# A change to a kernel

A Trainium2 kernel in Tile for eight cores. Each change is traced through the code before it is run; then its result is given, and at the end why.

## The inputs

From the reference program:

~~~python
D_MODEL = 1024
BATCH = 1
SEQ = 512
DEPTH = 1
D_MIX = D_MODEL
CONV_W = D_MIX // 4
LRU_W = (D_MIX - CONV_W) // 2
GLA_V = D_MIX - CONV_W - LRU_W
CONV_K = 31
LRU_CONV_K = 4
LRU_BLOCKS = 6
LRU_BW = LRU_W // LRU_BLOCKS
LRU_C = 8.0
GLA_HEADS = 4
GLA_DV = GLA_V // GLA_HEADS
GLA_DK = GLA_DV // 2
GLA_RANK = 16
GLA_TAU = 16.0
GLA_CHUNK = 64
IN_WIDTH = 2 * CONV_W + 2 * LRU_W + 2 * GLA_HEADS * GLA_DK + GLA_V + GLA_RANK + GLA_V
N_GROUPS = 4
EXPERTS_PER_GROUP = 4
TOP_K = 2
D_EXPERT = D_MODEL // 2
EPS = 1e-6
kernel_name = "hybrid_conv_rglru_gla_hmoe_adaln"
~~~

The reference program's inputs, by name, type and shape, before any split over the cores:

~~~text
x: bfloat16 [1, 512, 1024]
c: bfloat16 [1, 1024]
w_ada: bfloat16 [1, 1024, 6144]
b_ada: bfloat16 [1, 6144]
g_mix: bfloat16 [1, 1024]
w_in: bfloat16 [1, 1024, 2448]
conv_dw_w: bfloat16 [1, 31, 256]
conv_dw_b: bfloat16 [1, 256]
conv_ln_g: bfloat16 [1, 256]
conv_ln_b: bfloat16 [1, 256]
lru_conv_w: bfloat16 [1, 4, 384]
lru_conv_b: bfloat16 [1, 384]
lru_w_a: bfloat16 [1, 6, 64, 64]
lru_b_a: bfloat16 [1, 384]
lru_w_i: bfloat16 [1, 6, 64, 64]
lru_b_i: bfloat16 [1, 384]
lru_lam: bfloat16 [1, 384]
gla_w_gate: bfloat16 [1, 16, 192]
gla_b_gate: bfloat16 [1, 192]
gla_norm_g: bfloat16 [1, 384]
w_out: bfloat16 [1, 1024, 1024]
g_ffn: bfloat16 [1, 1024]
w_route_group: bfloat16 [1, 1024, 4]
b_route_group: bfloat16 [1, 4]
w_route_expert: bfloat16 [1, 4, 1024, 4]
b_route_expert: bfloat16 [1, 4, 4]
w_gate: bfloat16 [1, 4, 4, 1024, 512]
w_up: bfloat16 [1, 4, 4, 1024, 512]
w_down: bfloat16 [1, 4, 4, 512, 1024]
g_final: bfloat16 [1024]
~~~

## The kernel

This version passes the check below.

~~~python
from contextlib import ExitStack
import ml_dtypes
import numpy as np
from concourse import bass, mybir
from concourse.expressions import smin
BF = mybir.dt.bfloat16
F32 = mybir.dt.float32
F16 = mybir.dt.float16
ACT = mybir.ActivationFunctionType
ALU = mybir.AluOpType
AX = mybir.AxisListType
ET = mybir.EngineType
A8 = ("core_a", "core_b", "hbm")
RG = [list(range(8))]
EPS = 1e-6
NLE = "natural_log_exp_and_others"
EXO = "exp_and_others"
def input_shard_spec():
    exp = (None, ("core_a", "core_b"), "hbm", None, None)
    return {
        "w_ada": (None, A8, None),
        "c": (None, A8),
        "w_gate": exp,
        "w_up": exp,
        "w_down": exp,
    }
def _consts():
    p = np.arange(128)
    ident = (p[:, None] == p[None, :]).astype(np.float32)
    upper = (p[:, None] < p[None, :]).astype(np.float32)
    iota = np.broadcast_to(p[None, :], (128, 128)).astype(np.float32)
    tri = (p[:, None] <= p[None, :]).astype(np.float32)
    chm = ((p[:, None] % 32) == np.arange(32)[None, :]).astype(np.float32)
    sel = np.zeros((128, 4, 64), np.float32)
    for a in range(4):
        for q in range(128):
            sel[q, a, a * 16 + q % 16] = 1.0
    pair = (p[:, None] // 32 == p[None, :] // 32).astype(np.float32)
    rest = np.concatenate([upper, iota, tri, chm, sel.reshape(128, 256), pair], axis=1)
    return ident.astype(ml_dtypes.bfloat16), rest.astype(ml_dtypes.bfloat16)
def kernel(tc, ins, outs):
    nc = tc.nc
    V, S, G, T, SP = nc.vector, nc.scalar, nc.gpsimd, nc.tensor, nc.sync
    out = outs[0]
    c_id, c_rest = _consts()
    ident_d = nc.inline_tensor(c_id, name="kc_ident")
    rest_d = nc.inline_tensor(c_rest, name="kc_rest")
    def act(o, i, f, **kw):
        return S.activation(out=o, in_=i, func=f, **kw)
    def ts(eng, o, i, s1, s2, op0, op1=None, **kw):
        if op1 is None:
            return eng.tensor_scalar(out=o, in0=i, scalar1=s1, scalar2=None, op0=op0, **kw)
        return eng.tensor_scalar(out=o, in0=i, scalar1=s1, scalar2=s2, op0=op0, op1=op1, **kw)
    def stt(o, i, s, i1, op0, op1, **kw):
        return V.scalar_tensor_tensor(out=o, in0=i, scalar=s, in1=i1, op0=op0, op1=op1, **kw)
    def tt(eng, o, a, b, op):
        return eng.tensor_tensor(out=o, in0=a, in1=b, op=op)
    def exchange(o, i, stream=None, **kw):
        with tc.collective(replica_groups=RG, shared_outs=[o], sems=1, stream=stream) as cc:
            (sem,) = cc.sems
            inc = cc.remote_dma_broadcast_einops(o, i, remote_sem=sem, **kw)
            cc.wait_inc(sem, inc, acquire=[o])
    A2A = dict(rearrange="R (a p) S f -> S (R p) a f", sizes=dict(p=16))
    es = ExitStack()
    with es:
        sb = es.enter_context(tc.sbuf_pool(name="sb", bufs=1))
        es.enter_context(tc.manual_schedule(engines={ET.PE, ET.Activation, ET.DVE, ET.SP, ET.Pool}))
        def tl(shape, dt, name):
            return sb.tile(shape, dt, name=name)
        es0 = ExitStack()
        p0 = es0.enter_context(tc.sbuf_pool(name="ph0", bufs=1))
        def t0(shape, dt, name):
            return p0.tile(shape, dt, name=name)
        ps1 = ExitStack()
        pp = ps1.enter_context(tc.psum_pool(name="pp1", bufs=1, reuse_waits="tile"))
        def pt(shape, dt, tag, bufs=1):
            return pp.tile(shape, dt, name=tag, tag=tag, bufs=bufs)
        ccol = tl([128, 1], BF, "ccol")
        G.dma_start(out=ccol[:], in_=ins["c"][0].rearrange("(p o) -> p o", o=1))
        S.preload_act_table_set(NLE)
        wa = tl([128, 6144], BF, "wa")
        wad = ins["w_ada"][0]
        ident = tl([128, 128], BF, "ident")
        S.dma_start(out=ident[:], in_=ident_d[:])
        x_sb = t0([128, 4, 1024], BF, "x_sb")
        xd = ins["x"][0]
        for j in range(2):
            SP.dma_start(out=wa[:, 1024 * j:1024 * j + 1024], in_=wad[:, 1024 * j:1024 * j + 1024])
        for a in range(4):
            SP.dma_start(out=x_sb[:, a, :], in_=xd[a * 128:(a + 1) * 128, :])
        rows2 = tl([56, 128], BF, "rows2")
        S.dma_start(out=rows2[0:48, :], in_=ins["b_ada"][0].rearrange("(j p) -> j p", p=128))
        S.dma_start(out=rows2[48:56, :], in_=ins["g_mix"][0].rearrange("(j p) -> j p", p=128))
        warm = tl([128, 512], BF, "warm")
        V.memset(warm[:], 0.0)
        kb = tl([128, 4], F32, "kb")
        for j, val in enumerate((1024 * EPS, 1e-18, 96 * EPS, EPS)):
            V.memset(kb[:, j:j + 1], val)
        onesf = tl([128, 128], F32, "onesf")
        V.memset(onesf[:], 1.0)
        onesb = tl([128, 128], BF, "onesb")
        V.memset(onesb[:], 1.0)
        wi = tl([128, 8, 432], BF, "wi")
        V.memset(wi[:, :, 240:256], 0.0)
        V.memset(wi[:, :, 176:192], 0.0)
        rows1 = tl([42, 64], BF, "rows1")
        V.memset(rows1[:], 0.0)
        wgz = tl([64, 48], BF, "wgz")
        V.memset(wgz[:], 0.0)
        def rsq(o, i, col, n):
            act(o, i, ACT.Ln, bias=kb[0:n, col:col + 1])
            act(o, o, ACT.Exp, scale=-0.5)
        def warmup(tag, n, bufs=1):
            pw_ = pt([128, 512], F32, tag, bufs)
            for j in range(n):
                T.matmul(pw_[:], warm[:, 0:128], warm[:], start=True, stop=True)
        warmup("pA", 9)
        bulk = []
        def load(o, i):
            d = SP.dma_start(out=o, in_=i)
            if len(bulk) >= 3:
                tc.add_manual_dep(d.ins, bulk[-3].ins.name,
                                  mybir.DependencyInfo(mybir.DependencyClass.Sync, mybir.DependencyReason.DATA),
                                  reason="bulk loads leave room for exchanges")
            bulk.append(d)
        gpid = G.partition_id()
        gblk = G.snap(smin(gpid, 5))
        ghead = G.snap(gpid // 2)
        G.dma_start(out=rows1[0:4, :], in_=ins["lru_conv_w"][0][:, bass.ds(gblk * 64, 64)])
        pid = SP.partition_id()
        blk = SP.snap(smin(pid, 5))
        head = SP.snap(pid // 2)
        wv = ins["w_in"][0].rearrange("(k p) c -> p k c", p=128)
        segs = [
            (0, 64, blk * 64 + 512), (64, 64, blk * 64 + 896),
            (256, 32, pid * 32), (288, 32, pid * 32 + 256), (320, 48, pid * 48 + 2064), (368, 16, None),
            (128, 48, head * 48 + 1280), (192, 48, head * 48 + 1472),
            (384, 48, pid * 48 + 1664),
        ]
        for o, w, src in segs:
            sl = slice(2048, 2064) if src is None else bass.ds(src, w)
            load(wi[:, :, o:o + w], wv[:, :, sl])
        lw = tl([64, 2, 64], BF, "lw")
        SP.dma_start(out=lw[:, 0, :], in_=ins["lru_w_a"][0][bass.ds(blk, 1), :, :].rearrange("b i j -> (b i) j"))
        SP.dma_start(out=lw[:, 1, :], in_=ins["lru_w_i"][0][bass.ds(blk, 1), :, :].rearrange("b i j -> (b i) j"))
        SP.dma_start(out=wgz[48:64, :], in_=ins["gla_w_gate"][0][:, bass.ds(head * 48, 48)])
        rows3 = tl([15, 128], BF, "rows3")
        SP.dma_start(out=rows3[12:15, :], in_=ins["gla_norm_g"][0].rearrange("(r a p) -> a r p", a=3, p=16))
        SP.dma_start(out=rows3[0:8, :], in_=ins["g_ffn"][0].rearrange("(j p) -> j p", p=128))
        SP.dma_start(out=rows3[8:10, :], in_=ins["conv_ln_g"][0].rearrange("(r a p) -> a r p", a=2, p=16))
        SP.dma_start(out=rows3[10:12, :], in_=ins["conv_ln_b"][0].rearrange("(r a p) -> a r p", a=2, p=16))
        rest = tl([128, 800], BF, "rest")
        SP.dma_start(out=rest[:], in_=rest_d[:])
        upper, iota, tri, chm = rest[:, 0:128], rest[:, 128:256], rest[:, 256:384], rest[:, 384:416]
        sel = rest[:, 416:672].rearrange("p (a m) -> p a m", a=4)
        pair = rest[:, 672:800]
        for j in range(2, 6):
            load(wa[:, 1024 * j:1024 * j + 1024], wad[:, 1024 * j:1024 * j + 1024])
        xo = tl([64, 1024], BF, "xo")
        load(xo[:], xd[bass.ds(pid * 64, 64), :])
        wr = tl([128, 8, 20], BF, "wr")
        load(wr[:, :, 0:4], ins["w_route_group"][0].rearrange("(k p) g -> p k g", p=128))
        for g in range(4):
            load(wr[:, :, 4 + 4 * g:8 + 4 * g],
                         ins["w_route_expert"][0, g].rearrange("(k p) e -> p k e", p=128))
        rb = tl([1, 20], BF, "rb")
        load(rb[:, 0:4], ins["b_route_group"][:, :])
        load(rb[:, 4:20], ins["b_route_expert"][:, :, :].rearrange("l g e -> l (g e)"))
        wo = tl([128, 9, 1024], BF, "wo")
        wod = ins["w_out"][0]
        for a in range(2):
            load(wo[:, a, :], wod[0:256, :].rearrange("(r a p) d -> a r p d", a=2, p=16)[a])
        for a in range(4):
            load(wo[0:96, 2 + a, :], wod[256:640, :].rearrange("(r a p) d -> a r p d", a=4, p=16)[a])
        for a in range(3):
            load(wo[:, 6 + a, :], wod[640:1024, :].rearrange("(r a p) d -> a r p d", a=3, p=16)[a])
        gfB = tl([64, 1024], BF, "gfB")
        load(gfB[:], ins["g_final"].rearrange("(o d) -> o d", o=1).to_broadcast([64, 1024]))
        wg = tl([128, 2, 8, 512], BF, "wg")
        wu = tl([128, 2, 8, 512], BF, "wu")
        wd = tl([128, 2, 4, 1024], BF, "wd")
        def load_expert(e):
            for w_, nm in ((wg, "w_gate"), (wu, "w_up")):
                for h in range(4):
                    load(w_[:, e, 2 * h:2 * h + 2, :],
                         ins[nm][0, 0, e].rearrange("(k p) f -> p k f", p=128)[:, 2 * h:2 * h + 2, :])
            for h in range(4):
                load(wd[:, e, h:h + 1, :],
                     ins["w_down"][0, 0, e].rearrange("(k p) f -> p k f", p=128)[:, h:h + 1, :])
        load_expert(0)
        cf = tl([128, 4], F32, "cf")
        cc2 = tl([128, 2], BF, "cc2")
        ts(V, cf[:, 0:1], ccol[:], -1.0, 80.0, ALU.mult, ALU.min)
        act(cf[:, 0:1], cf[:, 0:1], ACT.Exp)
        ts(V, cf[:, 1:2], cf[:, 0:1], 1.0, None, ALU.add)
        V.reciprocal(cf[:, 1:2], cf[:, 1:2])
        tt(V, cf[:, 2:3], cf[:, 1:2], ccol[:], ALU.mult)
        V.tensor_copy(cc2[:, 0:1], cf[:, 2:3])
        tt(V, cc2[:, 1:2], cf[:, 2:3], cc2[:, 0:1], ALU.subtract)
        identf = tl([128, 128], F32, "identf")
        part = tl([128, 48], F32, "part")
        pall1 = tl([128, 8, 16], F32, "pall1")
        pall2 = tl([128, 8, 32], F32, "pall2")
        modc = tl([128, 48], F32, "modc")
        pm = pt([128, 16, 2], F32, "pB")
        for j in range(16):
            T.matmul(pm[:, j, :], wa[:, j * 128:(j + 1) * 128], cc2[:], start=True, stop=True)
        warmup("pA", 3)
        V.tensor_reduce(out=part[:, 0:16], in_=pm[:], axis=AX.X, op=ALU.add)
        exchange(pall1[:], part[:, 0:16], stream="m1", repeat="R p f -> S p R f")
        cols2 = tl([128, 56], F32, "cols2")
        pc2 = pt([128, 56], BF, "pB")
        T.transpose(pc2[:], rows2[:], ident[0:56, 0:56])
        warmup("pA", 5)
        for j, nm in enumerate(["lru_conv_b", "lru_b_a", "lru_b_i", "lru_lam"]):
            G.dma_start(out=rows1[4 + j:5 + j, :], in_=ins[nm][:, bass.ds(gblk * 64, 64)])
        G.dma_start(out=rows1[8:9, 0:48], in_=ins["gla_b_gate"][:, bass.ds(ghead * 48, 48)])
        G.dma_start(out=rows1[9:10, 0:48], in_=ins["gla_norm_g"][:, bass.ds(gpid * 48, 48)])
        G.dma_start(out=rows1[10:41, 0:32], in_=ins["conv_dw_w"][0][:, bass.ds(gpid * 32, 32)])
        G.dma_start(out=rows1[41:42, 0:32], in_=ins["conv_dw_b"][:, bass.ds(gpid * 32, 32)])
        ss = tl([128, 4], F32, "ss")
        rinv = tl([128, 4], F32, "rinv")
        junk = t0([128, 1024], BF, "junk")
        junk2 = t0([128, 1024], BF, "junk2")
        dg = t0([128, 2, 4, 128], BF, "dg")
        def sqsum(eng, a):
            if eng is V:
                stt(junk2[:], x_sb[:, a, :], 1.0, x_sb[:, a, :], ALU.mult, ALU.mult, accum_out=ss[:, a:a + 1])
            else:
                act(junk[:], x_sb[:, a, :], ACT.Square, accum_out=ss[:, a:a + 1])
        def diags(b):
            for a in range(b, b + 2):
                stt(dg[:, 1, a, :], ident[:], rinv[:, a:a + 1], dg[:, 0, a, :], ALU.mult, ALU.subtract)
        sqsum(S, 0)
        sqsum(V, 1)
        sqsum(S, 2)
        V.tensor_copy(cols2[:], pc2[:])
        sqsum(V, 3)
        rsq(rinv[:, 0:2], ss[:, 0:2], 0, 128)
        for a in range(2):
            act(dg[:, 0, a, :], ident[:], ACT.Copy, scale=rinv[:, a:a + 1])
        rsq(rinv[:, 2:4], ss[:, 2:4], 0, 128)
        for a in range(2, 4):
            act(dg[:, 0, a, :], ident[:], ACT.Copy, scale=rinv[:, a:a + 1])
        diags(0)
        s1 = tl([128, 8], F32, "s1")
        V.tensor_reduce(out=modc[:, 0:16], in_=pall1[:].rearrange("p r f -> p f r"), axis=AX.X, op=ALU.add)
        tt(V, modc[:, 0:16], modc[:, 0:16], cols2[:, 0:16], ALU.add)
        stt(s1[:], modc[:, 8:16], 1.0, cols2[:, 48:56], ALU.add, ALU.mult)
        ts(V, s1[:], s1[:], 32.0, None, ALU.mult)
        diags(2)
        def xn_part(px, k, a):
            for j in range(2):
                T.matmul(px[:, a * 128:(a + 1) * 128], x_sb[:, a, k * 128:(k + 1) * 128], dg[:, j, a, :],
                         start=j == 0, stop=j == 1)
        xns = [pt([128, 512], F32, "xn", 4) for k in range(4)]
        xns += [pt([128, 512], F32, "pC"), pt([128, 512], F32, "pV")]
        for k in range(6):
            for a in range(2):
                xn_part(xns[k], k, a)
        for k in range(6):
            for a in range(2, 4):
                xn_part(xns[k], k, a)
        pc1 = pt([64, 42], BF, "pA")
        T.transpose(pc1[:], rows1[:], ident[0:42, 0:42])
        def xnorm(k):
            px = pt([128, 512], F32, "xn", 4)
            for a in range(4):
                xn_part(px, k, a)
            return px
        cols1 = tl([64, 42], F32, "cols1")
        pairf = tl([128, 128], F32, "pairf")
        upf = tl([128, 128], F32, "upf")
        hf = [t0([128, 512], F32, f"hf{i}") for i in range(4)]
        hh = tl([128, 8, 512], BF, "hh")
        hl = tl([128, 8, 512], BF, "hl")
        lruw = tl([64, 2, 64], F32, "lruw")
        wgf = tl([64, 48], F32, "wgf")
        hb = tl([128, 1], F32, "hb")
        sp4 = tl([64, 8], F32, "sp4")
        wcol = tl([128, 8], F32, "wcol")
        wdg = tl([128, 8, 32], F16, "wdg")
        def params():
            ts(V, hb[0:64, :], cols1[:, 5:6], 0.5, None, ALU.mult)
            ts(V, hb[64:128, :], cols1[:, 6:7], 0.5, None, ALU.mult)
            act(sp4[:, 0:1], cols1[:, 7:8], ACT.Abs)
            act(sp4[:, 1:2], sp4[:, 0:1], ACT.Exp, scale=-1.0)
            act(sp4[:, 2:3], sp4[:, 1:2], ACT.Ln, bias=1.0)
            ts(V, sp4[:, 3:4], cols1[:, 7:8], -1.0, 0.0, ALU.mult, ALU.max)
        def params2():
            tt(V, sp4[:, 3:4], sp4[:, 3:4], sp4[:, 2:3], ALU.add)
            ts(V, sp4[:, 7:8], cols1[:, 8:9], -1.0, None, ALU.mult)
            ts(V, sp4[:, 4:5], sp4[:, 3:4], 4.0, None, ALU.mult)
            ts(V, sp4[:, 5:6], sp4[:, 3:4], -4.0, None, ALU.mult)
            ts(V, sp4[:, 6:7], sp4[:, 3:4], -8.0, None, ALU.mult)
        def proj(dst, c0, k):
            for j, hx in enumerate((hh, hl)):
                T.matmul(dst[:], wi[:, k, c0:c0 + 128], hx[:, k, :], start=k == 0 and j == 0, stop=k == 7 and j == 1)
        LAG = 3
        for k in range(8):
            t = hf[k % 4]
            act(t[:], xns[k][:], ACT.Identity, scale=s1[:, k:k + 1], bias=modc[:, k:k + 1])
            (G if k % 4 else V).tensor_copy(hh[:, k, :], t[:])
            tt(V, hl[:, k, :], t[:], hh[:, k, :], ALU.subtract)
            if k + 6 < 8:
                xns.append(xnorm(k + 6))
            if k == 0:
                act(cols1[:], pc1[:], ACT.Copy)
                G.tensor_copy(identf[:], ident[:])
                pA = pt([128, 512], F32, "pA")
                pB = pt([128, 512], F32, "pB")
            if k == 4:
                pC = pt([128, 512], F32, "pC")
                pV = pt([128, 4, 48], F32, "pV")
            proj(pA, 0, k)
            if k >= 4:
                proj(pC, 256, k - 4)
        params()
        S.preload_act_table_set(EXO)
        G.tensor_copy(lruw[:], lw[:])
        G.tensor_copy(wgf[:], wgz[:])
        es0.close()
        es1 = ExitStack()
        p1 = es1.enter_context(tc.sbuf_pool(name="ph1", bufs=1, reuse_waits="tile"))
        def t1(shape, dt, name):
            return p1.tile(shape, dt, name=name)
        u4 = t1([128, 544], F16, "u4")
        G.memset(u4[:], 0.0)
        xb = t1([64, 512], F32, "xb")
        xb2 = t1([128, 512], F32, "xb2")
        ysq = t1([64, 512], F32, "ysq")
        qg = t1([64, 512], F32, "qg")
        ga = t1([48, 512], F32, "ga")
        gst = t1([48, 512], F32, "gst")
        def conv4(j):
            d = 3 - j
            stt(xb[:, d:512], pA[0:64, 0:512 - d], cols1[:, j:j + 1], xb[:, d:512], ALU.mult, ALU.add)
        def projv(a):
            for k in range(8):
                for j, hx in enumerate((hh, hl)):
                    T.matmul(pV[:, a, :], hx[:, k, a * 128:(a + 1) * 128], wi[:, k, 384:432],
                             start=k == 0 and j == 0, stop=k == 7 and j == 1)
        for k in range(4, 8):
            proj(pC, 256, k)
        for k in range(2):
            proj(pB, 128, k)
        act(xb[:], pA[0:64, :], ACT.Identity, scale=cols1[:, 3:4], bias=cols1[:, 4:5])
        for j in range(3):
            conv4(j)
        params2()
        act(qg[:], pC[64:128, :], ACT.Copy)
        tC = t1([112, 512], F32, "tC")
        act(tC[:], pC[0:112, :], ACT.Tanh, scale=0.5)
        act(ysq[:], pA[64:128, :], ACT.Square, scale=(0.7978845608028654 * 0.044715) ** 0.5)
        stt(ysq[:], ysq[:], 0.7978845608028654, pA[64:128, :], ALU.add, ALU.mult)
        G.tensor_copy(xb2[64:128, :], xb[:])
        G.memset(wcol[96:128, 7:8], 0.0)
        for i in range(4):
            n = 8 if i < 3 else 7
            ts(G, wcol[32 * i:32 * i + 32, 0:n],
               cols1[0:32, 10 + i:10 + i + 4 * (n - 1) + 1:4], 0.5, None, ALU.mult)
        for g in range(8):
            ts(G, wdg[:, g, :], chm, wcol[:, g:g + 1], None, ALU.mult)
        yth = ysq
        act(yth[:], ysq[:], ACT.Tanh)
        pR = pt([128, 512], F32, "xn", 4)
        T.matmul(pR[:], lruw[:].rearrange("p g c -> p (g c)"), xb[:], start=True, stop=True)
        pG = pt([48, 512], F32, "xn", 4)
        T.matmul(pG[:], wgf[:], qg[:], start=True, stop=True)
        stt(u4[0:32, 30:542], tC[32:64, :], 1.0, pC[0:32, :], ALU.add, ALU.mult)
        for i in range(1, 4):
            V.tensor_copy(u4[32 * i:32 * i + 32, 30 - i:542 - i], u4[0:32, 30:542])
        thr = t1([128, 512], F32, "thr")
        act(thr[:], pR[:], ACT.Tanh, scale=0.5, bias=hb[:])
        tv = t1([64, 512], F32, "tv")
        act(tv[:], thr[0:64, :], ACT.Tanh, scale=sp4[:, 4:5], bias=sp4[:, 4:5])
        av = t1([64, 512], F32, "av")
        act(av[:], thr[0:64, :], ACT.Exp, scale=sp4[:, 5:6], bias=sp4[:, 5:6])
        S.preload_act_table_set(NLE)
        ts(V, gst[:], pG[:], cols1[0:48, 8:9], 0.0, ALU.add, ALU.min)
        stt(ga[:], gst[:], 2.0, pG[:], ALU.mult, ALU.subtract)
        act(ga[:], ga[:], ACT.Exp, bias=sp4[0:48, 7:8])
        act(ga[:], ga[:], ACT.Ln, bias=1.0)
        for k in range(2, 4):
            proj(pB, 128, k)
        pcv = pt([32, 512], F32, "xn", 4)
        for g in range(8):
            T.matmul(pcv[:], wdg[:, g, :], u4[:, 4 * g:4 * g + 512], start=g == 0, stop=g == 7)
        for k in range(4, 8):
            proj(pB, 128, k)
        m1 = t1([64, 512], F32, "m1")
        tt(V, m1[:], av[:], av[:], ALU.mult)
        stt(m1[:], m1[:], 1.0, tv[:], ALU.add, ALU.mult)
        yv = ysq
        stt(yv[:], yth[:], 1.0, pA[64:128, :], ALU.add, ALU.mult)
        ixb = t1([64, 512], F32, "ixb")
        stt(ixb[:], thr[64:128, :], 1.0, xb2[64:128, :], ALU.add, ALU.mult)
        act(m1[:], m1[:], ACT.Ln, bias=kb[0:64, 1:2])
        act(m1[:], m1[:], ACT.Exp, scale=0.5)
        msgC = t1([32, 512], F32, "msgC")
        act(msgC[:], pcv[:], ACT.Identity, bias=cols1[0:32, 41:42])
        rcs = t1([128, 2, 2, 64], F32, "rcs")
        rc = rcs[:, 0]
        exchange(rc, msgC[:].rearrange("q (s t) -> q s t", s=8), stream="c", **A2A)
        gB = gst
        V.tensor_tensor_scan(out=gB[:], data0=gst[:], data1=ga[:], initial=0.0, op0=ALU.add, op1=ALU.subtract)
        mid = gB[:, 63:448:128]
        gd = t1([48, 4, 128], F32, "gd")
        tt(V, gd[:], gB[:].rearrange("p (n c) -> p n c", c=128), mid.unsqueeze(2).to_broadcast([48, 4, 128]), ALU.subtract)
        gf = t1([48, 3], F32, "gf")
        tt(V, gf[:], gB[:, 191:448:128], gB[:, 63:320:128], ALU.subtract)
        gd2 = gd[:].rearrange("p n c -> p (n c)")
        gc = ga
        act(gc[:], gd2, ACT.Exp, scale=1.0 / 16.0)
        gr = t1([48, 512], F32, "gr")
        act(gr[:], gd2, ACT.Exp, scale=-1.0 / 16.0)
        act(gf[:], gf[:], ACT.Exp, scale=1.0 / 16.0)
        tt(V, m1[:], m1[:], ixb[:], ALU.mult)
        qin = ga
        stt(qin[:], pB[0:48, :], 48.0 ** -0.5, gc[:], ALU.mult, ALU.mult)
        kin = gr
        tt(V, kin[:], pB[64:112, :], gr[:], ALU.mult)
        for a in range(4):
            projv(a)
        psc = pt([128, 4, 128], F32, "xn", 4)
        pkt = pt([128, 4, 48], F32, "xn", 4)
        for n in range(4):
            sl = slice(128 * n, 128 * n + 128)
            T.matmul(psc[:, n, :], kin[:, sl], qin[:, sl], start=True, stop=True)
        for n in range(3):
            T.transpose(pkt[:, n, :], kin[:, 128 * n:128 * n + 128], identf[0:48, 0:48])
        hv = m1
        V.tensor_tensor_scan(out=hv[:], data0=av[:], data1=m1[:], initial=0.0, op0=ALU.mult, op1=ALU.add)
        vt = t1([128, 4, 48], F32, "vt")
        act(vt[:], pV[:], ACT.Copy)
        sc = t1([128, 4, 128], F32, "sc")
        tt(V, sc[:], psc[:], tri.unsqueeze(1).to_broadcast([128, 4, 128]), ALU.mult)
        pm2 = pt([128, 32, 2], F32, "xn", 4)
        def modulate(j0, j1):
            for j in range(j0, j1):
                T.matmul(pm2[:, j, :], wa[:, (16 + j) * 128:(17 + j) * 128], cc2[:], start=True, stop=True)
        act(rcs[:, 1], rc, ACT.Square)
        kt = t1([128, 3, 48], F32, "kt")
        act(kt[:], pkt[:, 0:3, :], ACT.Copy)
        pln = pt([128, 2, 64], F32, "xn", 4)
        for a in range(2):
            T.matmul(pln[:], onesf[:], rcs[:, :, a, :], start=a == 0, stop=a == 1)
        pkv = pt([48, 3, 48], F32, "pB")
        for n in range(3):
            T.matmul(pkv[:, n, :], kt[:, n, :], vt[:, n, :], start=True, stop=True)
        kvg = t1([48, 3, 48], F32, "kvg")
        tt(V, kvg[:], pkv[:], gf[:].unsqueeze(2).to_broadcast([48, 3, 48]), ALU.mult)
        for n in range(1, 3):
            stt(kvg[:, n, :], kvg[:, n - 1, :], gf[:, n:n + 1], kvg[:, n, :], ALU.mult, ALU.add)
        msgL = t1([64, 512], F32, "msgL")
        stt(msgL[:], hv[:], 0.25, yv[:], ALU.mult, ALU.mult)
        rL = t1([128, 4, 64], F32, "rL")
        mu = t1([128, 64], F32, "mu")
        ts(V, mu[:], pln[:, 0, :], 1.0 / 256, None, ALU.mult)
        var = t1([128, 64], F32, "var")
        tt(V, var[:], mu[:], mu[:], ALU.mult)
        stt(var[:], pln[:, 1, :], 1.0 / 256, var[:], ALU.mult, ALU.subtract)
        rsq(var[:], var[:], 3, 128)
        tt(V, rc, rc, mu[:].unsqueeze(1).to_broadcast([128, 2, 64]), ALU.subtract)
        exchange(rL[:], msgL[:].rearrange("q (s t) -> q s t", s=8), stream="l", **A2A)
        ogv = t1([48, 512], F32, "ogv")
        stt(ogv[:], tC[64:112, :], 1.0, pC[64:112, :], ALU.add, ALU.mult)
        rO = t1([128, 3, 64], F32, "rO")
        exchange(rO[:], ogv[:].rearrange("q (s t) -> q s t", s=8), stream="o", **A2A)
        po = pt([48, 512], F32, "xn", 4)
        for n in range(4):
            T.matmul(po[:, 128 * n:128 * n + 128], vt[:, n, :], sc[:, n, :], start=n == 0, stop=False)
        for n in range(1, 4):
            sl = slice(128 * n, 128 * n + 128)
            T.matmul(po[:, sl], kvg[:, n - 1, :], qin[:, sl], start=False, stop=n == 3)
        msgG = t1([48, 512], F32, "msgG")
        act(msgG[:], po[:], ACT.Copy)
        rG = t1([128, 3, 64], F32, "rG")
        exchange(rG[:], msgG[:].rearrange("q (s t) -> q s t", s=8), stream="g", **A2A)
        G.tensor_copy(pairf[:], pair)
        G.tensor_copy(upf[:], upper)
        ones16 = tl([128, 128], F16, "ones16")
        G.memset(ones16[:], 1.0)
        wrf = tl([128, 8, 20], F32, "wrf")
        G.tensor_copy(wrf[:], wr[:])
        rbf = tl([1, 20], F32, "rbf")
        G.tensor_copy(rbf[:], rb[:])
        pc3 = pt([128, 15], BF, "pV")
        T.transpose(pc3[:], rows3[:], ident[0:15, 0:15])
        cols3 = tl([128, 15], F32, "cols3")
        act(cols3[:, 0:12], pc3[:, 0:12], ACT.Copy)
        act(cols3[:, 12:15], pc3[:, 12:15], ACT.Copy, scale=0.5 * 96.0 ** 0.5)
        pxo = pt([128, 8, 64], BF, "pC")
        for k in range(8):
            T.transpose(pxo[:, k, :], xo[:, k * 128:(k + 1) * 128], ident[0:64, 0:64])
        xoT = t1([128, 8, 64], BF, "xoT")
        act(xoT[:], pxo[:], ACT.Copy)
        def split(n, nm):
            hi = tl([128, n, 64], F16, nm + "h")
            lo = tl([128, n, 64], F16, nm + "l")
            return hi, lo
        mxC, mxL, mxG = split(2, "mxC"), split(4, "mxL"), split(3, "mxG")
        def split_into(m, src):
            act(m[0][:], src, ACT.Copy)
            tt(V, m[1][:], src, m[0][:], ALU.subtract)
        tt(V, rc, rc, var[:].unsqueeze(1).to_broadcast([128, 2, 64]), ALU.mult)
        for a in range(2):
            ts(V, rc[:, a, :], rc[:, a, :], cols3[:, 8 + a:9 + a], cols3[:, 10 + a:11 + a], ALU.mult, ALU.add)
        lth = t1([128, 2, 64], F32, "lth")
        ts(V, lth[:], rc, -1.0, 40.0, ALU.mult, ALU.min)
        act(lth[:], lth[:], ACT.Exp)
        act(lth[:], lth[:], ACT.Ln, bias=1.0)
        act(lth[:], lth[:], ACT.Exp, scale=-1.0)
        tt(V, lth[:], lth[:], rc, ALU.mult)
        split_into(mxC, lth[:])
        modulate(0, 32)
        V.tensor_reduce(out=part[:, 16:48], in_=pm2[:], axis=AX.X, op=ALU.add)
        exchange(pall2[:], part[:, 16:48], stream="m2", repeat="R p f -> S p R f")
        pX = [pt([128, 4, 64], F32, "pA"), pt([128, 4, 64], F32, "pV")]
        x1T = tl([128, 8, 64], F32, "x1T")
        x1b = t1([128, 8, 64], BF, "x1b")
        def oproj(chunks, first, last, js=range(8)):
            for j in js:
                for i, (m, a, w, n) in enumerate(chunks):
                    T.matmul(pX[j // 4][:, j % 4, :], wo[0:n, w, j * 128:(j + 1) * 128], m[0:n, a, :],
                             start=first and i == 0 and j % 4 == 0, stop=last and i == len(chunks) - 1 and j % 4 == 3)
        def parts(m, n, w0, rows=128):
            return [(m[v], a, w0 + a, rows) for v in range(2) for a in range(n)]
        split_into(mxL, rL[:])
        oproj(parts(mxL, 4, 2, 96), True, False, range(4))
        gsq = t1([128, 3, 64], F32, "gsq")
        act(gsq[:], rG[:], ACT.Square)
        for a in range(3):
            stt(rG[:, a, :], rG[:, a, :], cols3[:, 12 + a:13 + a], rO[:, a, :], ALU.mult, ALU.mult)
        gs1 = t1([128, 64], F32, "gs1")
        V.tensor_reduce(out=gs1[:], in_=gsq[:].rearrange("p a t -> p t a"), axis=AX.X, op=ALU.add)
        pgs = pt([128, 64], F32, "xn", 4)
        T.matmul(pgs[:], pairf[:], gs1[:], start=True, stop=True)
        oproj(parts(mxL, 4, 2, 96), True, False, range(4, 8))
        gri = t1([128, 64], F32, "gri")
        rsq(gri[:], pgs[:], 2, 128)
        tt(V, rG[:], rG[:], gri[:].unsqueeze(1).to_broadcast([128, 3, 64]), ALU.mult)
        split_into(mxG, rG[:])
        oproj(parts(mxC, 2, 0), False, False)
        load_expert(1)
        V.tensor_reduce(out=modc[:, 16:48], in_=pall2[:].rearrange("p r f -> p f r"), axis=AX.X, op=ALU.add)
        tt(V, modc[:, 16:48], modc[:, 16:48], cols2[:, 16:48], ALU.add)
        gt1, sh2, sc2, gt2 = modc[:, 16:24], modc[:, 24:32], modc[:, 32:40], modc[:, 40:48]
        s2 = tl([128, 8], F32, "s2")
        stt(s2[:], sc2, 1.0, cols3[:, 0:8], ALU.add, ALU.mult)
        ts(V, s2[:], s2[:], 32.0, None, ALU.mult)
        wrs = tl([128, 8, 20], F32, "wrs")
        tt(V, wrs[:], wrf[:], s2[:].unsqueeze(2).to_broadcast([128, 8, 20]), ALU.mult)
        lbt = t1([128, 8, 20], F32, "lbt")
        tt(V, lbt[:], wrf[:], sh2.unsqueeze(2).to_broadcast([128, 8, 20]), ALU.mult)
        lbs = t1([128, 20], F32, "lbs")
        V.tensor_reduce(out=lbs[:], in_=lbt[:].rearrange("p k e -> p e k"), axis=AX.X, op=ALU.add)
        oproj(parts(mxG, 3, 6), False, True)
        plb = pt([64, 20], F32, "pC")
        T.matmul(plb[:], onesf[:, 0:64], lbs[:], start=True, stop=False)
        T.matmul(plb[:], onesf[0:1, 0:64], rbf[:], start=False, stop=True)
        lbB = tl([64, 20], F32, "lbB")
        act(lbB[:], plb[:], ACT.Copy)
        for j in range(8):
            stt(x1T[:, j, :], pX[j // 4][:, j % 4, :], gt1[:, j:j + 1], xoT[:, j, :], ALU.mult, ALU.add)
        gdg = tl([128, 8, 128], F16, "gdg")
        tt(G, gdg[:], ident[:].unsqueeze(1).to_broadcast([128, 8, 128]),
           gt2.unsqueeze(2).to_broadcast([128, 8, 128]), ALU.mult)
        sqx = t1([128, 8, 64], BF, "sqx")
        for h in range(2):
            act(sqx[:, 4 * h:4 * h + 4, :], x1T[:, 4 * h:4 * h + 4, :], ACT.Square)
        act(x1b[:], x1T[:], ACT.Copy)
        pss = pt([64, 1], F32, "xn", 4)
        for k in range(8):
            T.matmul(pss[:], sqx[:, k, :], onesb[:, 0:1], start=k == 0, stop=k == 7)
        plg = pt([64, 20], F32, "xn", 4)
        for k in range(8):
            T.matmul(plg[:], x1T[:, k, :], wrs[:, k, :], start=k == 0, stop=k == 7)
        pxb = pt([64, 1024], BF, "xn", 4)
        for k in range(8):
            T.transpose(pxb[:, k * 128:(k + 1) * 128], x1b[:, k, :], ident[:])
        ri2 = tl([64, 1], F32, "ri2")
        rsq(ri2[:], pss[:], 0, 64)
        lg = tl([64, 20], F32, "lg")
        stt(lg[:], plg[:], ri2[:], lbB[:], ALU.mult, ALU.add)
        xnb = [tl([64, 512], BF, f"xnb{h}") for h in range(2)]
        xall = [tl([128, 4, 512], BF, f"xall{h}") for h in range(2)]
        r = tl([64, 64], F32, "r")
        gmx, gs_, tot, ws_ = r[:, 0:1], r[:, 1:2], r[:, 2:3], r[:, 3:4]
        gd_, neg, top, lm, dl, we = r[:, 4:8], r[:, 8:12], r[:, 12:20], r[:, 20:36], r[:, 36:52], lg[:, 4:20]
        V.tensor_reduce(out=gmx, in_=lg[:, 0:4], axis=AX.X, op=ALU.max)
        ts(V, neg, lg[:, 0:4], gmx, -1e30, ALU.is_lt, ALU.mult)
        tt(V, lm.rearrange("p (g e) -> p g e", g=4), lg[:, 4:20].rearrange("p (g e) -> p g e", g=4),
           neg.unsqueeze(2).to_broadcast([64, 4, 4]), ALU.add)
        V.max(out=top, in_=lm)
        ts(V, dl, lm, top[:, 0:1], -80.0, ALU.subtract, ALU.max)
        ts(V, gd_, lg[:, 0:4], gmx, None, ALU.subtract)
        act(dl, dl, ACT.Exp)
        act(gd_, gd_, ACT.Exp, accum_out=gs_)
        act(xnb[0][:], pxb[:, 0:512], ACT.Copy, scale=ri2[:])
        stt(we, lm, top[:, 1:2], dl, ALU.is_ge, ALU.mult, accum_out=ws_)
        tt(V, tot, ws_, gs_, ALU.mult)
        V.reciprocal(tot, tot)
        comb = tl([64, 16], F32, "comb")
        ts(V, comb[:], we, tot, None, ALU.mult)
        act(xnb[1][:], pxb[:, 512:1024], ACT.Copy, scale=ri2[:])
        ps1.close()
        es1.close()
        ps2 = ExitStack()
        pp = ps2.enter_context(tc.psum_pool(name="pp2", bufs=1, reuse_waits="tile"))
        p2 = es.enter_context(tc.sbuf_pool(name="ph2", bufs=1, reuse_waits="tile"))
        def t2(shape, dt, name):
            return p2.tile(shape, dt, name=name)
        def share(h):
            exchange(xall[h][:], xnb[h][:], stream=f"x{h}", repeat="R (a p) f -> S (R p) a f", sizes=dict(p=16))
        cw = tl([128, 4, 2], F32, "cw")
        share(0)
        exchange(cw[:], comb[:], stream="w", rearrange="R (a p) (S e) -> S (R p) a e", sizes=dict(p=16))
        share(1)
        S.preload_act_table_set("silu_and_others")
        g2B = tl([128, 1024], F32, "g2B")
        for h in range(2):
            pgb = pt([128, 512], F32, "ph", 3)
            T.matmul(pgb[:], ones16[:], gdg[:, 4 * h:4 * h + 4, :].rearrange("p k c -> p (k c)"), start=True, stop=True)
            act(g2B[:, h * 512:(h + 1) * 512], pgb[:], ACT.Copy)
        pf = [pt([64, 512], F32, f"pf{h}") for h in range(2)]
        for k in range(8):
            T.matmul(pf[k // 4][:, (k % 4) * 128:(k % 4) * 128 + 128], x1T[:, k, :], identf[:],
                     start=k % 4 == 0, stop=False)
        warmup("ph", 3, 3)
        mkb = tl([128, 4, 2], BF, "mkb")
        ts(V, mkb[:], cw[:], 0.0, None, ALU.is_gt)
        mk = tl([128, 4, 2], F32, "mk")
        V.tensor_copy(mk[:], mkb[:])
        ppos = pt([128, 4, 2], F32, "ps", 1)
        T.matmul(ppos[:], upper, mkb[:], start=True, stop=False)
        for a in range(3):
            T.matmul(ppos[:, a + 1:4, :], onesb[:], mkb[:, a:a + 1, :].to_broadcast([128, 3 - a, 2]), start=False, stop=a == 2)
        warmup("ph", 4, 3)
        pos = tl([128, 4, 2], F32, "pos")
        V.tensor_copy(pos[:], ppos[:])
        cwb = tl([128, 4, 2], BF, "cwb")
        G.tensor_copy(cwb[:], cw[:])
        P = t2([128, 4, 2, 128], BF, "P")
        for a in range(4):
            for e in range(2):
                ts(V, P[:, a, e, :], iota, pos[:, a, e:e + 1], mk[:, a, e:e + 1], ALU.is_equal, ALU.mult)
        hs = t2([128, 8, 256], BF, "hs")
        for k in range(8):
            ph = pt([128, 256], F32, "ph", 3)
            for a in range(4):
                T.matmul(ph[:], xall[k // 4][:, a, (k % 4) * 128:(k % 4) * 128 + 128], P[:, a, :, :].rearrange("p e s -> p (e s)"),
                         start=a == 0, stop=a == 3)
            if k % 2:
                act(hs[:, k, :], ph[:], ACT.Identity, scale=s2[:, k:k + 1], bias=sh2[:, k:k + 1])
            else:
                ts(V, hs[:, k, :], ph[:], s2[:, k:k + 1], sh2[:, k:k + 1], ALU.mult, ALU.add)
        pw = pt([128, 2], F32, "ps", 1)
        for e in range(2):
            for a in range(4):
                T.matmul(pw[:, e:e + 1], P[:, a, e, :], cwb[:, a, e:e + 1], start=a == 0, stop=a == 3)
        ws = tl([128, 2], F32, "ws")
        V.tensor_copy(ws[:], pw[:])
        ys = t2([128, 2, 1024], BF, "ys")
        PT = t2([128, 2, 4, 128], BF, "PT")
        def down(e):
            for h in range(2):
                sl = slice(h * 512, (h + 1) * 512)
                py = pt([128, 512], F32, "ph", 3)
                for m in range(4):
                    T.matmul(py[:], hid[e][:, m, :], wd[:, e, m, sl], start=m == 0, stop=m == 3)
                stt(ys[:, e, sl], py[:], ws[:, e:e + 1], g2B[:, sl], ALU.mult, ALU.mult)
        hid = []
        for e in range(2):
            pg = pt([128, 4, 128], F32, "pg")
            pu = pt([128, 4, 128], F32, "pu")
            for w_, dst in ((wg, pg), (wu, pu)):
                for m in range(4):
                    for k in range(8):
                        T.matmul(dst[:, m, :], w_[:, e, k, m * 128:(m + 1) * 128], hs[:, k, e * 128:(e + 1) * 128],
                                 start=k == 0, stop=k == 7)
                if e and w_ is wg:
                    down(0)
            sg = t2([128, 4, 128], F32, f"sg{e}")
            act(sg[:], pg[:], ACT.Silu)
            hd = t2([128, 4, 128], BF, f"hid{e}")
            tt(V, hd[:], sg[:], pu[:], ALU.mult)
            hid.append(hd)
            ppt = pt([128, 4, 128], BF, "ps", 1)
            for a in range(4):
                T.transpose(ppt[:, a, :], P[:, a, e, :], ident[:])
            act(PT[:, e, :, :], ppt[:], ACT.Copy)
        down(1)
        S.preload_act_table_set(NLE)
        gfF = t2([64, 1024], F32, "gfF")
        G.tensor_scalar(out=gfF[:], in0=gfB[:], scalar1=32.0, scalar2=None, op0=ALU.mult)
        ss3 = tl([64, 4], F32, "ss3")
        junk3 = t2([64, 512], BF, "junk3")
        rvs = []
        for h in range(2):
            sl = slice(h * 512, h * 512 + 512)
            ysb = t2([128, 4, 512], BF, f"ysb{h}")
            for a in range(4):
                psy = pt([128, 512], F32, ("pg", "pu", "ph", "ph")[a], (1, 1, 3, 3)[a])
                for e in range(2):
                    T.matmul(psy[:], PT[:, e, a, :], ys[:, e, sl], start=e == 0, stop=e == 1)
                if a % 2:
                    act(ysb[:, a, :], psy[:], ACT.Copy)
                else:
                    V.tensor_copy(ysb[:, a, :], psy[:])
            rv = t2([128, 4, 512], BF, f"rv{h}")
            exchange(rv[:], ysb[:], stream=f"y{h}", rearrange="R (S p) a f -> S (R p) a f", sizes=dict(p=16))
            rvs.append(rv)
        xg = [t2([64, 512], F32, f"xg{h}") for h in range(2)]
        for h in range(2):
            for a in range(4):
                T.matmul(pf[h][:], sel[:, a, :], rvs[h][:, a, :], start=False, stop=a == 3)
            act(junk3[:], pf[h][:], ACT.Square, accum_out=ss3[:, h:h + 1])
            if h:
                tt(V, ss3[:, 2:3], ss3[:, 0:1], ss3[:, 1:2], ALU.add)
                rsq(ss3[:, 3:4], ss3[:, 2:3], 0, 64)
            tt(V, xg[h][:], pf[h][:], gfF[:, h * 512:h * 512 + 512], ALU.mult)
        for h in range(2):
            sl = slice(h * 512, h * 512 + 512)
            res = t2([64, 512], BF, f"res{h}")
            if h:
                ts(V, res[:], xg[h][:], ss3[:, 3:4], None, ALU.mult)
            else:
                act(res[:], xg[h][:], ACT.Copy, scale=ss3[:, 3:4])
            fo = t2([64, 8, 512], BF, f"fo{h}")
            exchange(fo[:], res[:], stream=f"f{h}", repeat="R p f -> S p R f")
            SP.dma_start(out=out[0][:, sl].rearrange("(r p) f -> p r f", p=64), in_=fo[:])
        ps2.close()
~~~

## The check

Each version is built for the chip and then run in the instruction-level simulator with its race detector on. The run must end, and the outputs must be finite and agree with the reference within bounds. A version can fail by a data race, a semaphore race, a deadlock, NaN or inf, wrong values, a read of memory that it has not written, or a refusal by the build. The simulator fills memory that was never written with NaN and refuses most reads of bytes that still belong to an earlier tile. Tile gives a tile its slot at its first write; tiles of one tag take their slots in the order in which the code first writes them, while other ready work may be reordered; a deadlock over slots is found when the kernel is built. The race detector takes semaphore waits and drains, with what follows from them, as order. Queue order serves between TensorE's matmuls and transposes, except in the row-tile case below; on another engine it does not order a compute instruction's write after an earlier compute instruction's read, whatever the distance. It also counts as data races, when nothing orders them, two engines on one PSUM bank and 32-partition quadrant, reads included; two matmuls from different row tiles of one tiling mode into one bank and quadrant; and two Pool instructions in which different Q7 cores both read or both write the same 16 partitions, the cores being counted from each operand's start partition. A wait on an engine's compute instruction covers its earlier compute instructions. Most reads of SBUF or PSUM bytes last written under another tensor's name are refused, padding included.

## Change 1, to the kernel above

~~~diff
--- before.py
+++ after.py
@@ -563,28 +563,31 @@
         act(lbB[:], plb[:], ACT.Copy)
         for j in range(8):
             stt(x1T[:, j, :], pX[j // 4][:, j % 4, :], gt1[:, j:j + 1], xoT[:, j, :], ALU.mult, ALU.add)
-        gdg = tl([128, 8, 128], F16, "gdg")
-        tt(G, gdg[:], ident[:].unsqueeze(1).to_broadcast([128, 8, 128]),
-           gt2.unsqueeze(2).to_broadcast([128, 8, 128]), ALU.mult)
         sqx = t1([128, 8, 64], BF, "sqx")
+        pxb = [pt([64, 512], BF, "xn", 4) for h in range(2)]
+        pss = pt([64, 1], F32, "xn", 4)
+        xnb = [tl([64, 512], BF, f"xnb{h}") for h in range(2)]
+        xall = [tl([128, 4, 512], BF, f"xall{h}") for h in range(2)]
+        def share(h):
+            exchange(xall[h][:], xnb[h][:], stream=f"x{h}", repeat="R (a p) f -> S (R p) a f", sizes=dict(p=16))
         for h in range(2):
-            act(sqx[:, 4 * h:4 * h + 4, :], x1T[:, 4 * h:4 * h + 4, :], ACT.Square)
-        act(x1b[:], x1T[:], ACT.Copy)
-        pss = pt([64, 1], F32, "xn", 4)
-        for k in range(8):
-            T.matmul(pss[:], sqx[:, k, :], onesb[:, 0:1], start=k == 0, stop=k == 7)
+            sl = slice(4 * h, 4 * h + 4)
+            act(x1b[:, sl, :], x1T[:, sl, :], ACT.Copy)
+            act(sqx[:, sl, :], x1T[:, sl, :], ACT.Square)
+            for k in range(4):
+                T.transpose(pxb[h][:, k * 128:(k + 1) * 128], x1b[:, 4 * h + k, :], ident[:])
+            for k in range(4 * h, 4 * h + 4):
+                T.matmul(pss[:], sqx[:, k, :], onesb[:, 0:1], start=k == 0, stop=k == 7)
+            V.tensor_copy(xnb[h][:], pxb[h][:])
+            share(h)
         plg = pt([64, 20], F32, "xn", 4)
         for k in range(8):
             T.matmul(plg[:], x1T[:, k, :], wrs[:, k, :], start=k == 0, stop=k == 7)
-        pxb = pt([64, 1024], BF, "xn", 4)
-        for k in range(8):
-            T.transpose(pxb[:, k * 128:(k + 1) * 128], x1b[:, k, :], ident[:])
-        ri2 = tl([64, 1], F32, "ri2")
-        rsq(ri2[:], pss[:], 0, 64)
+        comb = tl([64, 8, 3], F32, "comb")
+        ri2 = comb[:, 0, 2:3]
+        rsq(ri2, pss[:], 0, 64)
         lg = tl([64, 20], F32, "lg")
-        stt(lg[:], plg[:], ri2[:], lbB[:], ALU.mult, ALU.add)
-        xnb = [tl([64, 512], BF, f"xnb{h}") for h in range(2)]
-        xall = [tl([128, 4, 512], BF, f"xall{h}") for h in range(2)]
+        stt(lg[:], plg[:], ri2, lbB[:], ALU.mult, ALU.add)
         r = tl([64, 64], F32, "r")
         gmx, gs_, tot, ws_ = r[:, 0:1], r[:, 1:2], r[:, 2:3], r[:, 3:4]
         gd_, neg, top, lm, dl, we = r[:, 4:8], r[:, 8:12], r[:, 12:20], r[:, 20:36], r[:, 36:52], lg[:, 4:20]
@@ -597,13 +600,11 @@
         ts(V, gd_, lg[:, 0:4], gmx, None, ALU.subtract)
         act(dl, dl, ACT.Exp)
         act(gd_, gd_, ACT.Exp, accum_out=gs_)
-        act(xnb[0][:], pxb[:, 0:512], ACT.Copy, scale=ri2[:])
+        act(comb[:, 1:8, 2:3], ri2.unsqueeze(1).to_broadcast([64, 7, 1]), ACT.Copy)
         stt(we, lm, top[:, 1:2], dl, ALU.is_ge, ALU.mult, accum_out=ws_)
         tt(V, tot, ws_, gs_, ALU.mult)
         V.reciprocal(tot, tot)
-        comb = tl([64, 16], F32, "comb")
-        ts(V, comb[:], we, tot, None, ALU.mult)
-        act(xnb[1][:], pxb[:, 512:1024], ACT.Copy, scale=ri2[:])
+        ts(V, comb[:, :, 0:2], we.rearrange("p (s e) -> p s e", e=2), tot, None, ALU.mult)
         ps1.close()
         es1.close()
         ps2 = ExitStack()
@@ -611,12 +612,11 @@
         p2 = es.enter_context(tc.sbuf_pool(name="ph2", bufs=1, reuse_waits="tile"))
         def t2(shape, dt, name):
             return p2.tile(shape, dt, name=name)
-        def share(h):
-            exchange(xall[h][:], xnb[h][:], stream=f"x{h}", repeat="R (a p) f -> S (R p) a f", sizes=dict(p=16))
-        cw = tl([128, 4, 2], F32, "cw")
-        share(0)
-        exchange(cw[:], comb[:], stream="w", rearrange="R (a p) (S e) -> S (R p) a e", sizes=dict(p=16))
-        share(1)
+        cw = tl([128, 4, 3], F32, "cw")
+        exchange(cw[:], comb[:].rearrange("p s e -> p (s e)"), stream="w", rearrange="R (a p) (S e) -> S (R p) a e", sizes=dict(p=16))
+        gdg = tl([128, 8, 128], F16, "gdg")
+        tt(G, gdg[:], ident[:].unsqueeze(1).to_broadcast([128, 8, 128]),
+           gt2.unsqueeze(2).to_broadcast([128, 8, 128]), ALU.mult)
         S.preload_act_table_set("silu_and_others")
         g2B = tl([128, 1024], F32, "g2B")
         for h in range(2):
@@ -629,9 +629,11 @@
                      start=k % 4 == 0, stop=False)
         warmup("ph", 3, 3)
         mkb = tl([128, 4, 2], BF, "mkb")
-        ts(V, mkb[:], cw[:], 0.0, None, ALU.is_gt)
+        ts(V, mkb[:], cw[:, :, 0:2], 0.0, None, ALU.is_gt)
         mk = tl([128, 4, 2], F32, "mk")
         V.tensor_copy(mk[:], mkb[:])
+        mri = tl([128, 4, 2], F32, "mri")
+        tt(V, mri[:], mkb[:], cw[:, :, 2:3].to_broadcast([128, 4, 2]), ALU.mult)
         ppos = pt([128, 4, 2], F32, "ps", 1)
         T.matmul(ppos[:], upper, mkb[:], start=True, stop=False)
         for a in range(3):
@@ -640,27 +642,25 @@
         pos = tl([128, 4, 2], F32, "pos")
         V.tensor_copy(pos[:], ppos[:])
         cwb = tl([128, 4, 2], BF, "cwb")
-        G.tensor_copy(cwb[:], cw[:])
+        G.tensor_copy(cwb[:], cw[:, :, 0:2])
+        Pg = t2([128, 4, 2, 128], BF, "Pg")
         P = t2([128, 4, 2, 128], BF, "P")
-        for a in range(4):
-            for e in range(2):
-                ts(V, P[:, a, e, :], iota, pos[:, a, e:e + 1], mk[:, a, e:e + 1], ALU.is_equal, ALU.mult)
+        def slots(dst, wt):
+            for a in range(4):
+                for e in range(2):
+                    ts(V, dst[:, a, e, :], iota, pos[:, a, e:e + 1], wt[:, a, e:e + 1], ALU.is_equal, ALU.mult)
+        slots(Pg, mri)
         hs = t2([128, 8, 256], BF, "hs")
         for k in range(8):
             ph = pt([128, 256], F32, "ph", 3)
             for a in range(4):
-                T.matmul(ph[:], xall[k // 4][:, a, (k % 4) * 128:(k % 4) * 128 + 128], P[:, a, :, :].rearrange("p e s -> p (e s)"),
+                T.matmul(ph[:], xall[k // 4][:, a, (k % 4) * 128:(k % 4) * 128 + 128], Pg[:, a, :, :].rearrange("p e s -> p (e s)"),
                          start=a == 0, stop=a == 3)
             if k % 2:
                 act(hs[:, k, :], ph[:], ACT.Identity, scale=s2[:, k:k + 1], bias=sh2[:, k:k + 1])
             else:
                 ts(V, hs[:, k, :], ph[:], s2[:, k:k + 1], sh2[:, k:k + 1], ALU.mult, ALU.add)
-        pw = pt([128, 2], F32, "ps", 1)
-        for e in range(2):
-            for a in range(4):
-                T.matmul(pw[:, e:e + 1], P[:, a, e, :], cwb[:, a, e:e + 1], start=a == 0, stop=a == 3)
-        ws = tl([128, 2], F32, "ws")
-        V.tensor_copy(ws[:], pw[:])
+        slots(P, mk)
         ys = t2([128, 2, 1024], BF, "ys")
         PT = t2([128, 2, 4, 128], BF, "PT")
         def down(e):
@@ -686,6 +686,13 @@
             hd = t2([128, 4, 128], BF, f"hid{e}")
             tt(V, hd[:], sg[:], pu[:], ALU.mult)
             hid.append(hd)
+            if not e:
+                pw = pt([128, 2], F32, "ps", 1)
+                for e in range(2):
+                    for a in range(4):
+                        T.matmul(pw[:, e:e + 1], P[:, a, e, :], cwb[:, a, e:e + 1], start=a == 0, stop=a == 3)
+                ws = tl([128, 2], F32, "ws")
+                V.tensor_copy(ws[:], pw[:])
             ppt = pt([128, 4, 128], BF, "ps", 1)
             for a in range(4):
                 T.transpose(ppt[:, a, :], P[:, a, e, :], ident[:])
~~~

### Trace

1. The diff, in order.
- Hunk 1: `gdg` leaves this place. `pxb` becomes two [64, 512] BF tiles of tag `xn` (4 bufs), and `pss` shares the tag. `xnb`, `xall` and `share` move up. Loop `h` casts, squares, transposes, sums, copies and shares each half. `comb` becomes [64, 8, 3], and `ri2` is its column `[:, 0, 2:3]`.
- Hunk 2: the two scaled ACT copies into `xnb` go. `comb[:, 1:8, 2:3]` receives `ri2`, and `comb[:, :, 0:2]` receives the weights.
- Hunk 3: `cw` becomes [128, 4, 3], streams x0 and x1 now precede `w`, and `gdg` is written on Pool here.
- Hunk 4: `mkb` reads `cw[:, :, 0:2]`, and a new `mri` = `mkb` × column 2 of `cw`.
- Hunk 5: new `Pg` in pool `ph2`. `slots(Pg, mri)` feeds `hs`, `slots(P, mk)` follows, and the `pw`/`ws` block leaves.
- Hunk 6: the `pw`/`ws` block reappears inside the expert loop under `if not e:`, with its own `for e in range(2)`; tag `ps`, 1 buf.

2. Tag `xn`. First writes in code order are `pgs` (earlier), `pxb[0]`, `pss`, `pxb[1]`, `plg`. Is a slot missing? There are four slots, and the last four tiles fill exactly four. `pgs` is last read by the Ln in `rsq(gri...)`, which feeds `rG`, `mxG`, `oproj` and so `x1T`; it is finished before `plg` needs a slot. The older tiles `pm2`, `po` and `pln` have readers further back. No later tile carries the tag before `ps1.close()`. The tag closes.

3. PSUM content of the loop. At h=0, k=0..3 transpose into `pxb[0]` columns 0..511 and `pss` takes k=0..3 with `start` at k=0. At h=1, k=4..7 go to `pxb[1]`, and `pss` takes 4..7 with `stop` at 7. Can the transposes clear the bits of the open `pss` group? The Trainium skill's PSUM page says clearing is confined to the bank of the output. [64, 512] BF is 1 KiB padded to a bank of its own, so `pss` lies in another bank and its sum survives. `V.tensor_copy(xnb[h][:], pxb[h][:])` reads one PSUM input and writes SBUF, which is legal.

4. The early shares. Each `xall[h]` is a tile of `sb`, opened first and closed last, so its bytes carry no earlier phase tile. `exchange` acquires it with `cc.wait_inc(sem, inc, acquire=[o])`, each call with its own `sems=1` and a distinct stream. Every core runs the same order x0, x1, w. The source `xnb[h]` is written once, before its share. Nothing writes it again, since both ACT copies are gone.

5. `comb`. Is each of its 24 columns written before stream `w` reads it? Column 2 of slot 0 comes from `rsq(ri2, ...)`, column 2 of slots 1..7 from `act(comb[:, 1:8, 2:3], ...)`, shape [64, 7, 1], and columns 0:2 of all eight slots from `ts(V, comb[:, :, 0:2], ...)` over 16 values of `we`. That is 1 + 7 + 16 = 24. `(S e)` splits 24 into 8 × 3, matching the [128, 4, 3] of `cw`. Complete.

6. Values. `xnb` now holds unscaled `x1T`. `Pg` carries `mri`, the rounded 1/norm, so `ph` gathers x·ri in place of gathering an already scaled row. Where the mask is 0, `mri` is 0. `P` is still 0/1 for the scatter. One bf16 rounding moves from the rows to the factor, a loss of like size. The algebra holds.

7. `gdg` on Pool. Its reader is the `pgb` matmul, two lines below, and Tile orders the pair; `gt2` lies in `modc`, long written. `ident` lives in `sb`. This closes.

8. `pw` in its new place. `ps` first writes: `ppos`, `pw`, then `ppt` twice, with 1 buf. `pw` is released by `V.tensor_copy(ws[:], pw[:])`, which stands before `ppt` in the code and needs only the `pw` matmuls; `P` and `cwb` are ready. No cycle. `ws` exists at the first trip, before `down(0)` reads it in the second.

9. The names in that block. What does `e` hold after it? The outer line is `for e in range(2):` and the inner is `for e in range(2):` as well, both in the body of `kernel`; Python gives them one variable.
Trip 1 starts with e = 0: `pg`, `pu`, `sg0`, `hid0` use 0. `if not e:` is true. The inner loop runs e = 0, then e = 1, and leaves e = 1.
The lines after it are `T.transpose(ppt[:, a, :], P[:, a, e, :], ident[:])` and `act(PT[:, e, :, :], ppt[:], ACT.Copy)`. With e = 1 they transpose `P[:, a, 1, :]` for a = 0..3 and write `PT[:, 1, :, :]`.
Trip 2: the outer iterator sets e = 1. `if e and w_ is wg: down(0)` runs as before, `if not e:` is false, and the transposes again write `PT[:, 1, :, :]`.

10. Does any other line write `PT[:, 0]`? `PT = t2([128, 2, 4, 128], BF, "PT")` is only the tile call; no memset names it, and the ACT copy above is its sole writer. So bytes 0..1023 of `PT` in each partition have no writer, and bytes 1024..2047 have two.

11. Does a read reach them? In the output loop, `for e in range(2): T.matmul(psy[:], PT[:, e, a, :], ys[:, e, sl], start=e == 0, stop=e == 1)` starts at h=0, a=0, e=0 with `PT[:, 0, 0, :]` as stationary operand. All 128 partitions of that read are unwritten under the name `PT`, on every core and every schedule.

12. What lies in those bytes? `ph2` opens after `ph0` and `ph1` have closed, so its space was likely used by tiles of those phases. In that case the bytes still belong to an earlier tensor and the read is refused. If the bytes were fresh they would hold NaN. The exact addresses are not printed, but `PT` sits after `Pg`, `P`, `hs` and `ys`, 2 + 2 + 4 + 4 = 12 KiB into `ph2`, while `ph0` alone holds 8 + 2 + 2 + 2 + 8 = 22 KiB. Overlap with an earlier tile is the natural reading.

13. Weighing. The early shares, the `xn` slots, the `comb` layout and the moved `pw` close. The shared name `e` leaves `PT[:, 0]` without a writer, and the first scatter matmul reads it whatever the order. A refused read of bytes not written under that name is the expected first failure.

Verdict before the run: it reads memory that it has not written, or goes out of bounds (chance of passing: 2 in 100).

### Result

The version read memory that it had not written, or went out of bounds.

~~~text
concourse.bass_interp.WorkerFailure: Worker process crashed during simulation: 1 (exit code 1), 2 (exit code 1), 3 (exit code 1), 4 (exit code 1), 5 (exit code 1), 6 (exit code 1), 7 (exit code 1), 8 (exit code 1)
Worker 1 raised RuntimeError: Attempt to read data for sbuf tensor PT_1181 (id: 130) accessed memory that's potentially conflicting with
- dg_278 (line 73, id: 41)
- gst_464 (line 326, id: 64)
(The other workers' errors are in this exception's `rai
~~~

## Trying a fix

Steps 9 to 12 found it. The refused tensor `PT_1181` is the tile whose half `PT[:, 0]` has no writer once the inner `for e in range(2)` leaves e = 1. The listed `dg_278` (line 73) and `gst_464` (line 326) are `ph0` and `ph1` tiles whose bytes it took. The inner loop needs another name.

~~~diff
--- before.py
+++ after.py
@@ -689,7 +689,7 @@
             if not e:
                 pw = pt([128, 2], F32, "ps", 1)
-                for e in range(2):
+                for i in range(2):
                     for a in range(4):
-                        T.matmul(pw[:, e:e + 1], P[:, a, e, :], cwb[:, a, e:e + 1], start=a == 0, stop=a == 3)
+                        T.matmul(pw[:, i:i + 1], P[:, a, i, :], cwb[:, a, i:i + 1], start=a == 0, stop=a == 3)
                 ws = tl([128, 2], F32, "ws")
                 V.tensor_copy(ws[:], pw[:])
~~~

With `i` inside, the first trip keeps e = 0, so `PT[:, 0]` and `PT[:, 1]` each get one writer before `psy` reads them. `pw` still fills both columns, and no later line relies on `i`. No tile or byte is added. What stays open is hidden by the first fault: the values after the later rounding of the row scale. These look sound in the trace. Chance of passing: 85 in 100.

The patched version passed the check.

The run confirms that with the inner index named `i` the change passes whole; the patched version was not run on a chip. It does not test any hunk alone, so none is proven singly. The patch cures the fault, adds no order and gives up no part of the change. The printed code shows no other place to mend: the loop in `slots` has its own `e`, local to that function.

## Why change 1 failed

The deciding rule is Python's: a nested `for` with the outer loop's name rebinds that one variable, and the outer iterator resets it only at the next trip. In the passing kernel the `pw` block stood before the expert loop, whose header then set `e` afresh, so the shared name was harmless.

A chip would be harmed: by the code, expert 0's scatter would use stale bytes (not run).

The trace in hindsight. Two details are false. Step 7 places the `pgb` matmul two lines below the write of `gdg`, while the code has it five lines below; the order it argues from is unaffected. Step 6 calls `mri` "the rounded 1/norm", but `mri` is F32, and the bf16 rounding comes when `slots` writes `Pg`; its count of one rounding stands.

Steps 9, 10 and 11 decided the case and hold. By declared order, likely the layout, `PT[:, 0]` covers bytes 12288 to 13312 of its pool, `dg` 12288 to 14336 and `gst` 11328 to 13376, which fits the overlap that step 12 guessed. The refusal came, and not NaN.

The patched version passes, which supports in the simulator the closings of steps 2 to 8. No second fault showed.

To carry over. When a block with its own loop is moved into another Python loop, check whether both use the same index name, and which value the lines after the block then see. A half-filled tile can be the result.
